# Two-layer sequence trunk with four mixers and a squared-ReLU feed-forward

A Trainium2 kernel in Tile, and a series of changes to it. Each change is traced through the code, then its result is given.

The kernel runs `DEPTH` = 2 layers over 1024 tokens of width 1024: four mixers, an output projection, a layer norm, and a squared-ReLU feed-forward followed by a second layer norm. In the projections and the feed-forward, each fp32 matmul operand is split by `A` and `V` into a hi and a lo F32R tile, and three products per pair accumulate in a PSUM bank that `V` or `A` then empties. The feed-forward goes in eight chunks of 512 columns; most are computed with seven block products in place of eight, and `run` emits the preparation of one step before the matmuls of the step ahead of it. SBUF tiles share slots by tag (8 of `w`, 13 of `z`, 13 of `m`, 2 of `wraw`), and PSUM tiles share the tags `g`, `s`, `t` and `o`. Tracked reads and writes of each tile order the engines and release the slots.

## The inputs

The reference program's inputs, by name, type and shape:

~~~text
x: float32 [1, 1024, 1024]
ln_in_g: float32 [1024]
ln_in_b: float32 [1024]
w_in: float32 [2, 1024, 3328]
conv_w: float32 [2, 4, 256]
conv_b: float32 [2, 256]
rg_wa: float32 [2, 4, 64, 64]
rg_ba: float32 [2, 4, 64]
rg_wx: float32 [2, 4, 64, 64]
rg_bx: float32 [2, 4, 64]
rg_lambda: float32 [2, 256]
ret_norm_g: float32 [2, 256]
hgrn_lb_logits: float32 [2, 256]
hgrn_norm_g: float32 [2, 256]
w_out: float32 [2, 1024, 1024]
ln1_g: float32 [2, 1024]
ln1_b: float32 [2, 1024]
w_up: float32 [2, 1024, 4096]
w_down: float32 [2, 4096, 1024]
ln2_g: float32 [2, 1024]
ln2_b: float32 [2, 1024]
~~~

## The kernel

This version passes the check below. Parts that the changes do not touch are left out, as marked.

~~~python
from contextlib import ExitStack, nullcontext
import numpy as np
import concourse.bass as bass
import concourse.tile as tile
from concourse import mybir
from concourse._compat import with_exitstack
F32 = mybir.dt.float32
F32R = mybir.dt.float32r
BF16 = mybir.dt.bfloat16
U8 = mybir.dt.uint8
I32 = mybir.dt.int32
AF = mybir.ActivationFunctionType
ALU = mybir.AluOpType
AX = mybir.AxisListType
P = 128
S = 1024
DM = 1024
DEPTH = 2
KT = DM // P
NT = S // P
GW = 256
NH = 4
DH = 64
DFF = 4096
LN_EPS = 1e-5
NORM_EPS = 1e-6
GATE_FLOOR = 1e-30
ALPHA = (2 * DEPTH) ** 0.25
LEVELS = (1, 2, 4, 8, 16, 32)
NRAW, NW, NM, NZ = 2, 4, 13, 13
NPG, NPS, NPT, NPO = 3, 2, 2, 1
(A_X, A_G, R_Q, R_K, R_V, R_G, S_Q, S_K, S_V, D_Q, D_F, D_V, D_G) = range(13)
R_CW, R_CB, R_BA, R_BX, R_LAM, R_RG, R_HG, R_LB, N_ROWS = 0, 16, 20, 24, 28, 32, 36, 40, 44
@with_exitstack
def trunk_kernel(ctx, tc, x, ln_in_g, ln_in_b, w_in, conv_w, conv_b, rg_wa, rg_ba, rg_wx, rg_bx, rg_lambda,
                 ret_norm_g, hgrn_lb_logits, hgrn_norm_g, w_out, ln1_g, ln1_b, w_up, w_down, ln2_g, ln2_b,
                 c_ident, c_neg16, c_lmask, c_diag, c_decay, c_rot, c_gam, out, dbg=None):
    nc = tc.nc
    V, A, T = nc.vector, nc.scalar, nc.tensor
    cpool = ctx.enter_context(tc.tile_pool(name="const", bufs=1))
    big = ctx.enter_context(tc.tile_pool(name="big", bufs=1))
    mid = ctx.enter_context(tc.tile_pool(name="mid", bufs=1))
    sm = ctx.enter_context(tc.tile_pool(name="small", bufs=8))
    pg = ctx.enter_context(tc.tile_pool(name="pg", bufs=NPG, space=bass.MemoryType.PSUM))
    pm = ctx.enter_context(tc.tile_pool(name="pm", bufs=1, space=bass.MemoryType.PSUM))
    dpool = ctx.enter_context(tc.tile_pool(name="spill", bufs=1, space=bass.MemoryType.DRAM))
    AHEAD = 3
    FIRST = ((0, 1), (1, 2), (2, 4), (4, 6), (6, 8))
    PROD = lambda s, n: t_m(s, n)
    def t_act(dt, shape, nm):
        return big.tile(shape, dt, tag="act", name=nm, bufs=8)
    def t_raw(nm):
        return big.tile([P, 1024], F32, tag="wraw", name=nm, bufs=NRAW)
    def t_w(nm):
        return big.tile([P, 1024], F32R, tag="w", name=nm, bufs=2 * NW)
    def t_z(shape, nm, dt=F32):
        return big.tile(shape, dt, tag="z", name=nm, bufs=NZ)
    def t_u(dt, shape, nm):
        return big.tile(shape, dt, tag="u", name=nm, bufs=4)
    def t_m(shape, nm):
        return mid.tile(shape, F32, tag="m", name=nm, bufs=NM)
    def t_s(shape, nm):
        return sm.tile(shape, F32, tag="s", name=nm, bufs=10)
    def p_g():
        return pg.tile([P, 512], F32, tag="g", name="pg")
    def p_s():
        return pm.tile([P, 512], F32, tag="s", name="ps", bufs=NPS)
    def p_t():
        return pm.tile([P, 512], F32, tag="t", name="pt", bufs=NPT)
    def p_o():
        return pm.tile([P, 512], F32, tag="o", name="po", bufs=NPO)
    def weave(*gens):
        gens = list(gens)
        while gens:
            gens = [g for g in gens if next(g, g) is not g]
    def boost():
        return tc.high_priority()
    K = {}
    K["eps"] = cpool.tile([P, 1], F32, name="eps")
    K["mv"], K["rs"] = cpool.tile([P, NT, 2], F32, name="mv"), cpool.tile([P, NT], F32, name="rs")
    V.memset(K["eps"], LN_EPS)
    A.activation(t_s([P, 1], "warm"), K["eps"], AF.Sqrt)
    def bcast_rows(vec):
        t = t_z([P, DM], "lnp")
        nc.sync.dma_start(out=t, in_=vec.rearrange("(o d) -> o d", o=1).to_broadcast([P, DM]))
        return t
    def rsqrt_small(var, scale, eps, n, nm):
        ve = t_s([P, n], nm + "ve")
        V.tensor_scalar(out=ve, in0=var, scalar1=scale, scalar2=eps, op0=ALU.mult, op1=ALU.add)
        r, t = t_s([P, n], nm + "r"), t_s([P, n], nm + "t")
        V.tensor_scalar(out=r.bitcast(I32), in0=ve.bitcast(I32), scalar1=1, scalar2=None, op0=ALU.logical_shift_right)
        V.tensor_scalar(out=r.bitcast(I32), in0=r.bitcast(I32), scalar1=-1.0, scalar2=float(0x5F3759DF),
                        op0=ALU.mult, op1=ALU.add)
        for _ in range(3):
            V.tensor_tensor(out=t, in0=r, in1=r, op=ALU.mult)
            V.scalar_tensor_tensor(out=t, in0=t, scalar=-0.5, in1=ve, op0=ALU.mult, op1=ALU.mult)
            V.scalar_tensor_tensor(out=r, in0=t, scalar=1.5, in1=r, op0=ALU.add, op1=ALU.mult)
        return r
    def ln_stats(zs, mv=None, r=None):
        n = len(zs)
        st = t_s([P, n, 2, 6], "lnst")
        mv = t_s([P, n, 2], "lnmv") if mv is None else mv
        for i, z in enumerate(zs):
            for j in range(2):
                V.bn_stats(out=st[:, i, j, :], in_=z[:, 512 * j:512 * j + 512])
            V.bn_aggr(out=mv[:, i, :], in_=st[:, i].rearrange("p a b -> p (a b)"))
        var = mv[:, :, 1]
        ve, t = t_s([P, n], "lnve"), t_s([P, n], "lnt")
        r = t_s([P, n], "lnr") if r is None else r
        A.activation(r, var, AF.Sqrt, bias=K["eps"])
        V.tensor_scalar(out=ve, in0=var, scalar1=LN_EPS, scalar2=-0.5, op0=ALU.add, op1=ALU.mult)
        V.reciprocal(out=r, in_=r)
        V.tensor_tensor(out=t, in0=r, in1=r, op=ALU.mult)
        V.tensor_tensor(out=t, in0=t, in1=ve, op=ALU.mult)
        V.scalar_tensor_tensor(out=r, in0=t, scalar=1.5, in1=r, op0=ALU.add, op1=ALU.mult)
        return mv[:, :, 0], r
    def ln_unit(zs):
        mean, r = ln_stats(zs)
        for i, z in enumerate(zs):
            V.tensor_scalar(out=z, in0=z, scalar1=mean[:, i:i + 1], scalar2=r[:, i:i + 1], op0=ALU.subtract,
                            op1=ALU.mult)
    def ln_full(z, gb, bb, dst, last):
        mean, r = ln_stats([z])
        w = 512 if last else DM
        for o in range(0, DM, w):
            c = slice(o, o + w)
            V.scalar_tensor_tensor(out=z[:, c], in0=z[:, c], scalar=mean, in1=gb[:, c], op0=ALU.subtract, op1=ALU.mult)
            V.scalar_tensor_tensor(out=z[:, c], in0=z[:, c], scalar=r, in1=bb[:, c], op0=ALU.mult, op1=ALU.add)
            nc.sync.dma_start(out=dst[:, c], in_=z[:, c])
    class Act:
        def __init__(self, nm):
            self.hi = [[None] * 2 for _ in range(2)]
            self.lo = [[None] * 2 for _ in range(2)]
            self.nm = nm
        def alloc(self, half, g):
            if self.hi[half][g] is None:
                self.hi[half][g] = t_act(F32R, [P, 4, 512], f"{self.nm}h{half}{g}")
                self.lo[half][g] = t_act(F32R, [P, 4, 512], f"{self.nm}l{half}{g}")
            return self.hi[half][g], self.lo[half][g]
        def get(self, which, kt, half):
            return (self.hi if which == 0 else self.lo)[half][kt // 4][:, kt % 4, :]
    def to_act(act, zs, nt, gcol, bcol, keep=None):
        half, o, n = nt // 4, (nt % 4) * P, len(zs)
        kn = 4 // n
        for g in range(KT // kn):
            pt = p_t().rearrange("p (k c) -> p k c", k=kn)
            k0 = kn * g
            if keep is None:
                h32 = t_m([P, kn, n * P], "h32")
            else:
                h32 = keep[half][k0 // 4][:, k0 % 4:k0 % 4 + kn, o:o + n * P]
            for j in range(kn):
                k = k0 + j
                for i in range(n):
                    T.transpose(pt[:, j, i * P:(i + 1) * P], zs[i][:, k * P:(k + 1) * P], ident)
                if n == 1 and j % 2:
                    V.tensor_scalar(out=h32[:, j, :], in0=pt[:, j, :], scalar1=gcol[:, k:k + 1],
                                    scalar2=bcol[:, k:k + 1], op0=ALU.mult, op1=ALU.add)
                else:
                    A.activation(h32[:, j, :], pt[:, j, :], AF.Identity, scale=gcol[:, k:k + 1], bias=bcol[:, k:k + 1])
            hi, lo = act.alloc(half, k0 // 4)
            hs, ls = [t[:, k0 % 4:k0 % 4 + kn, o:o + n * P] for t in (hi, lo)]
            A.activation(hs, h32, AF.Copy)
            V.tensor_tensor(out=ls, in0=h32, in1=hs.bitcast(F32), op=ALU.subtract)
    def split_w(raw, nm):
        hi, lo = t_w(nm + "h"), t_w(nm + "l")
        with boost():
            A.activation(hi, raw, AF.Copy)
            V.tensor_tensor(out=lo, in0=raw, in1=hi.bitcast(F32), op=ALU.subtract)
        return hi, lo
    def load_cols(w, cols, nm):
        parts = []
        for g in range(2):
            raw = t_raw(nm)
            rv = raw.rearrange("p (k c) -> p k c", k=4)
            o = 0
            for c0, n in cols:
                nc.sync.dma_start(out=rv[:, :, o:o + n],
                                  in_=w[512 * g:512 * g + 512, c0:c0 + n].rearrange("(k p) c -> p k c", p=P))
                o += n
            hi, lo = [t.rearrange("p (k c) -> p k c", k=4) for t in split_w(raw, nm)]
            parts += [(hi[:, k, :], lo[:, k, :]) for k in range(4)]
        return parts
    def load_rows(w, r0, nm):
        raw = t_raw(nm)
        nc.sync.dma_start(out=raw, in_=w[r0:r0 + P, :])
        return split_w(raw, nm)
    def mm3(ps, pairs):
        n = len(pairs)
        for i, ((ah, al), (bh, bl)) in enumerate(pairs):
            T.matmul(ps, ah, bh, start=(i == 0), stop=False)
            T.matmul(ps, ah, bl, start=False, stop=False)
            T.matmul(ps, al, bh, start=False, stop=(i == n - 1))
    def mm3_on(ps, pairs, first):
        n = len(pairs)
        for i, ((ah, al), (bh, bl)) in enumerate(pairs):
            for j, (a, b) in enumerate(((ah, bh), (ah, bl), (al, bh))):
                T.matmul(ps, a, b, start=(first and i == 0 and j == 0), stop=(i == n - 1 and j == 2),
                         skip_group_check=not first)
    def gemm_cm(w, mt, act, half):
        ps = p_g()
        c = slice(mt * P, mt * P + P)
        mm3(ps, [((w[k][0][:, c], w[k][1][:, c]), (act.get(0, k, half), act.get(1, k, half))) for k in range(KT)])
        return ps
    def gemm_tm(ps, w, act, nt):
        half, t = nt // 4, slice((nt % 4) * P, (nt % 4) * P + P)
        mm3(ps, [((act.get(0, k, half)[:, t], act.get(1, k, half)[:, t]), w[k])
                 for k in range(KT)])
    def gemm_tm_pair(w, act, pr):
        ps = p_g().rearrange("p (t c) -> p t c", t=2)
        for i in range(2):
            gemm_tm(ps[:, i, :], w, act, 2 * pr + i)
        return ps
    def rows_to_cols(col, rows):
        n = rows.shape[0]
        pt = p_t()
        T.transpose(pt[:, :n], rows, ident[:n, :n])
        A.activation(col, pt[:, :n], AF.Copy)
    def load_ln_params(nm, g, b, eng):
        g, b = [ap.rearrange("(r p) -> r p", p=P) if len(ap.shape) == 1 else ap.rearrange("l (k p) -> (l k) p", p=P)
                for ap in (g, b)]
        n = g.shape[0]
        rows = t_m([2 * n, P], "lnrow")
        for i, ap in enumerate((g, b)):
            eng.dma_start(out=rows[n * i:n * i + n, :], in_=ap)
        col = cpool.tile([P, 2 * n], F32, name=nm)
        rows_to_cols(col, rows)
        return col[:, :n], col[:, n:]
    def load_params():
# ... lines 230 to 239 left out
        col = cpool.tile([P, N_ROWS], F32, name="pcol")
        rows_to_cols(col, rows)
        lam = col[:, R_LAM:R_LAM + 4]
        cf = cpool.tile([P, 2, 4], F32, name="cf")
# ... lines 244 to 263 left out
        lb = cpool.tile([P, 2, 2, 2], F32, name="lb")
# ... lines 265 to 269 left out
    def seg(s, kt=None):
        return [(s * GW, GW)] if kt is None else [(s * GW + kt * P, P)]
    def proj_d(l, act, vt, gt):
        def spread(dst, ps, pr, fn):
            pv = ps.rearrange("p t (hp h e) -> p t hp h e", hp=2, h=2)
            c0 = 4 * (pr % 2)
            dv = dst[pr // 2][:, c0:c0 + 4].rearrange("p (t par) hp e -> p t par hp e", par=2)
            for par in range(2):
                for h in range(2):
                    fn(dv[DH * h:DH * h + DH, :, par], pv[DH * par:DH * par + DH, :, :, h, :])
        def silu(d, s_):
            A.activation(d, s_, AF.Sigmoid)
            V.tensor_tensor(out=d, in0=s_, in1=d, op=ALU.mult)
# ... lines 283 to 291 left out
    def mixer_d(l, act, vt, gt):
# ... lines 293 to 310 left out
        def unit(hp, half, q, k, f, state):
# ... lines 312 to 315 left out
            def pairs():
                for c in range(8):
                    for h in range(2):
                        yield c, hr[h], slice(c * DH, (c + 1) * DH)
            def scores():
                ps = p_s().rearrange("p (c t) -> p c t", c=8)
                for c, r, cs in pairs():
                    T.matmul(ps[r, c, :], k[r, cs], q[r, cs], start=True, stop=True)
                return ps
            def sums(prod, n):
                ps = p_s()[:, :n]
                T.matmul(ps, K["ones"], prod[:, :n], start=True, stop=True)
                return ps
# ... lines 329 to 391 left out
            if half == 0:
                V.memset(st[:, 0, :], 0.0)
                s_out = sm.tile([P, DH], F32, tag="dso", name="dso", bufs=2)
# ... lines 395 to 434 left out
    def mixer_c(l, act):
        vt = t_u(F32, [P, 8, 256], "cv")
        def proj_v():
            w = load_cols(w_in[l], seg(S_V), "wc")
            for pr in range(4):
                A.activation(vt[:, 2 * pr:2 * pr + 2, :], gemm_tm_pair(w, act, pr), AF.Copy)
# ... lines 441 to 461 left out
        def block(hp, nb, q, k, po):
            L = (nb + 1) * P
            segs = [(0, L)] if L <= 512 else [(512, L), (0, 512)]
            carry = [None, None]
            for (k0, k1) in segs:
# ... lines 467 to 496 left out
                for j in range(n):
                    kb = k0 // P + j
                    for par in range(2):
                        e = (2 * hp + par) * DH
                        T.matmul(po[DH * par:DH * par + DH, (nb % 4) * P:(nb % 4 + 1) * P],
                                 vt[:, kb, e:e + DH], wts[par][:, j * P:(j + 1) * P],
                                 start=(diag and j == 0), stop=(k0 == 0 and j == n - 1))
        def pair(hp, q, k):
            for half in range(2):
                po = p_o()
                for nb in range(4 * half, 4 * half + 4):
                    block(hp, nb, q, k, po)
                A.activation(y[:, hp, half * 512:half * 512 + 512], po, AF.Copy)
# ... lines 510 to 517 left out
        return y
    def proj_b(l, act, which, dst):
        for s in which:
            i = (s - R_Q) % 2
            w = load_cols(w_in[l], seg(s), "wb")
            for pr in range(4):
                ps = gemm_tm_pair(w, act, pr)
                d = dst[pr][:, i]
                if s == R_G:
                    A.activation(d, ps, AF.Sigmoid)
                    V.tensor_tensor(out=d, in0=ps, in1=d, op=ALU.mult)
                else:
                    A.activation(d, ps, AF.Copy)
# ... lines 531 to 543 left out
    def mixer_b(l, qk, vg, y):
        st = sm.tile([P, 2, P], F32, tag="bst", name="bst", bufs=1)
# ... lines 546 to 607 left out
    def proj_a(l, act):
        xs, gs = [], []
        for kt in range(2):
            w = load_cols(w_in[l], seg(A_X, kt) + seg(A_G, kt), "wa")
            xa, g = t_z([P, S], "axa"), t_z([P, S], "ag")
            for half in range(2):
                hs = slice(512 * half, 512 * half + 512)
                A.activation(xa[:, hs], gemm_cm(w, 0, act, half), AF.Copy)
                A.activation(g[:, hs], gemm_cm(w, 1, act, half), AF.Gelu_apprx_tanh)
            xs.append(xa), gs.append(g)
        return xs, gs
    def mixer_a(l, xs, gs, y):
# ... lines 620 to 627 left out
        def pc(row, kt):
            return col[:, row + 2 * l + kt:row + 2 * l + kt + 1]
        def unit(kt, half):
# ... lines 631 to 633 left out
            def cw(w):
                return col[:, R_CW + 8 * l + 2 * w + kt:R_CW + 8 * l + 2 * w + kt + 1]
# ... lines 636 to 660 left out
            if half == 0:
                hs[kt] = sm.tile([P, 1], F32, tag="ahs", name="ahs", bufs=2)
# ... lines 663 to 667 left out
    def cload(nm, ap, dt=F32):
        K[nm] = cpool.tile(list(ap.shape), dt, name=nm)
        if dt == F32:
            nc.scalar.dma_start(out=K[nm], in_=ap)
        else:
            t = t_m(list(ap.shape), "c32")
            nc.scalar.dma_start(out=t, in_=ap)
            V.tensor_copy(K[nm], t)
    spill = dpool.tile([NT, P, DM], F32, name="spill")
    resid = dpool.tile([NT, P, DM], F32, name="resid")
    def residual_rows(g, b):
        r = bcast_rows(g), bcast_rows(b)
        for t in r:
            V.tensor_scalar(out=t, in0=t, scalar1=ALPHA, scalar2=None, op0=ALU.mult)
        return r
    def residual(z, gb, bb):
        V.tensor_tensor(out=z, in0=z, in1=gb, op=ALU.mult)
        V.tensor_tensor(out=z, in0=z, in1=bb, op=ALU.add)
    def residual_spilled(g, b):
        r = t_u(F32, [P, 2, DM], "rgb")
        for i, v in enumerate((g, b)):
            nc.gpsimd.dma_start(out=r[:, i], in_=v.rearrange("(o d) -> o d", o=1).to_broadcast([P, DM]))
        V.tensor_scalar(out=r, in0=r, scalar1=ALPHA, scalar2=None, op0=ALU.mult)
        for nt in range(NT):
            for j in range(2):
                c = slice(512 * j, 512 * j + 512)
                t = t_m([P, 512], "rs")
                nc.gpsimd.dma_start(out=t, in_=spill[nt][:, c])
                residual(t, r[:, 0, c], r[:, 1, c])
                nc.gpsimd.dma_start(out=resid[nt][:, c], in_=t)
    act = Act("x0")
    zs = [t_z([P, DM], "z") for _ in range(NT)]
    def load_x(nt):
        nc.sync.dma_start(out=zs[nt], in_=x[0, nt * P:(nt + 1) * P, :])
    ident = cpool.tile([P, P], F32, name="ident")
# ... lines 703 to 725 left out
    K["ones"] = cpool.tile([P, P], F32, name="ones")
# ... lines 727 to 734 left out
    K["zero"] = cpool.tile([P, 1], F32, name="zero")
    V.memset(K["zero"], 0.0)
    for l in range(DEPTH):
# ... lines 738 to 743 left out
        ys[2] = mixer_c(l, act)
        qk = [t_z([P, 2, 2, 256], f"bqk{i}") for i in range(4)]
        proj_b(l, act, (R_Q, R_K), qk)
        rotary(qk)
        vg = [t_z([P, 2, 2, 256], f"bvg{i}") for i in range(4)]
        proj_b(l, act, (R_V,), vg)
        xs, gs = proj_a(l, act)
        ys[0] = t_u(F32, [P, 2, S], "ya")
        with boost():
            mixer_a(l, xs, gs, ys[0])
        proj_b(l, act, (R_G,), vg)
        ya = Act("y")
        def split_y(g, t0, n):
            half, o = t0 // 512, t0 % 512
            hi, lo = ya.alloc(half, g // 2)
            ks = slice(2 * (g % 2), 2 * (g % 2) + 2)
            src = ys[g][:, :, t0:t0 + n]
            A.activation(hi[:, ks, o:o + n], src, AF.Copy)
            V.tensor_tensor(out=lo[:, ks, o:o + n], in0=src, in1=hi[:, ks, o:o + n].bitcast(F32), op=ALU.subtract)
        for half in range(2):
            for g in (3, 2, 0):
                split_y(g, 512 * half, 512)
        ys[1] = t_u(F32, [P, 2, S], "yb")
        with boost():
            for pr, _ in enumerate(mixer_b(l, qk, vg, ys[1])):
                split_y(1, 256 * pr, 256)
        if dbg is not None and l == dbg[0]:
            for g in range(4):
                nc.sync.dma_start(out=dbg[1][g], in_=ys[g])
        KOUT = (3, 2, 0, 1)
        def load_out(n):
            got = {}
            for i, j in enumerate(KOUT):
                raw = t_raw("wo").rearrange("p (k c) -> p k c", k=2)
                nc.sync.dma_start(out=raw, in_=w_out[l][256 * j:256 * j + 256, 512 * n:512 * n + 512].rearrange(
                    "(k p) c -> p k c", p=P))
                with boost():
                    if n == 1 and i >= 2:
                        hl = [[mid.tile([P, 512], F32R, tag="m", name="wo", bufs=NM) for _ in range(2)] for _ in range(2)]
                        for k in range(2):
                            A.activation(hl[0][k], raw[:, k], AF.Copy)
                            V.tensor_tensor(out=hl[1][k], in0=raw[:, k], in1=hl[0][k].bitcast(F32), op=ALU.subtract)
                    else:
                        hl = [t_w("wo") if i < 2 else t_z([P, 1024], "wo", F32R) for _ in range(2)]
                        hl = [t.rearrange("p (k c) -> p k c", k=2) for t in hl]
                        A.activation(hl[0], raw, AF.Copy)
                        V.tensor_tensor(out=hl[1], in0=raw, in1=hl[0].bitcast(F32), op=ALU.subtract)
                        hl = [[t[:, k] for k in range(2)] for t in hl]
                got[j] = hl
            return got
        wo = [load_out(0)]
        zs = []
        for nt in range(NT):
            z = t_z([P, DM], "z")
            nc.sync.dma_start(out=z, in_=resid[nt])
            zs.append(z)
        gb, bb = residual_rows(ln1_g[l], ln1_b[l])
        act = Act("m")
        mv, rs = K["mv"], K["rs"]
        keep = [[t_u(F32, [P, 4, 512], f"f{h}{g}") for g in range(2)] for h in range(2)]
        wo.append(load_out(1))
        for n in range(2):
            for nt in range(NT):
                t = slice((nt % 4) * P, (nt % 4) * P + P)
                ps = p_g()
                mm3(ps, [((ya.get(0, 2 * j + k, nt // 4)[:, t], ya.get(1, 2 * j + k, nt // 4)[:, t]),
                          (wo[n][j][0][k], wo[n][j][1][k])) for j in KOUT for k in range(2)])
                zc = zs[nt][:, 512 * n:512 * n + 512]
                V.tensor_tensor(out=zc, in0=zc, in1=ps, op=ALU.add)
                if n == 1 and nt % 2:
                    pair = slice(nt - 1, nt + 1)
                    mean, r = ln_stats(zs[pair], mv[:, pair, :], rs[:, pair])
                    nb = t_s([P, 2], "lnnb")
                    V.scalar_tensor_tensor(out=nb, in0=mean, scalar=-1.0, in1=r, op0=ALU.mult, op1=ALU.mult)
                    zu = [t_z([P, DM], "zu") for _ in range(2)]
                    for i in range(2):
                        A.activation(zu[i], zs[nt - 1 + i], AF.Identity, scale=r[:, i:i + 1], bias=nb[:, i:i + 1])
                    to_act(act, zu, nt - 1, *[c[:, 8 * l:8 * l + 8] for c in ln1], keep)
        nxt = Act("x") if l + 1 < DEPTH else None
        NCH = DFF // 512
        def t_wf(nm):
            return big.tile([P, 2, 512], F32, tag="w", name=nm, bufs=2 * NW)
        class Quarter:
            def __init__(self, nm, parts):
                if parts:
                    self.parts = [t_m([P, 512], nm) for _ in range(2)]
                    self.ops = self.parts
                else:
                    t = t_wf(nm)
                    self.parts = [t[:, f] for f in range(2)]
                    self.ops = [t]
            def by(self, fn, *others):
                if len(self.ops) == 1 and all(isinstance(o, Quarter) is False or len(o.ops) == 1 for o in others):
                    fn(self.ops[0], *[o.ops[0] if isinstance(o, Quarter) else o for o in others])
                else:
                    for f in range(2):
                        fn(self.parts[f], *[o.parts[f] if isinstance(o, Quarter) else o[:, f] for o in others])
        def square(q):
            q.by(lambda t: A.activation(t, t, AF.Relu))
            q.by(lambda t: A.activation(t, t, AF.Square))
        def sub(out, x, y):
            V.tensor_tensor(out=out, in0=x, in1=y, op=ALU.subtract)
        def add(out, x, y):
            V.tensor_tensor(out=out, in0=x, in1=y, op=ALU.add)
        def run(steps):
            steps[0][0]()
            for i, (_, work) in enumerate(steps):
                if i + 1 < len(steps):
                    steps[i + 1][0]()
                work()
        def up_plain(c):
            base = [[Quarter(f"u{i}{j}", True) for j in range(2)] for i in range(2)]
            wu = [None, None]
            for j, half in ((0, 0), (1, 0), (0, 1), (1, 1)):
                if wu[j] is None:
                    wu[j] = load_cols(w_up[l], [(c * 512 + j * 256, 256)], "wu")
                for f in range(2):
                    u = base[half][j].parts[f]
                    A.activation(u, gemm_cm(wu[j], f, act, half), AF.Relu)
                    A.activation(u, u, AF.Square)
            return base
        sd = [[dpool.tile([P, 4, 512], F32R, name=f"sd{l}{i}{p}") for p in range(2)] for i in range(4)]
        def sums_of_input():
            (f11, f12), (f21, f22) = keep
            for j in range(2):
                v11, v12, v21, v22 = [t[:, 2 * j:2 * j + 2, :] for t in (f11, f12, f21, f22)]
                def put(i, src):
                    hi, lo = [t_z([P, 2, 512], f"sx{p}", F32R) for p in range(2)]
                    A.activation(hi, src, AF.Copy)
                    sub(lo, src, hi.bitcast(F32))
                    for p, t in enumerate((hi, lo)):
                        nc.gpsimd.dma_start(out=sd[i][p][:, 2 * j:2 * j + 2, :], in_=t)
                add(v22, v21, v22)
                put(0, v22)
                sub(v22, v22, v11)
                put(1, v22)
                sub(v21, v11, v21)
                put(2, v21)
                sub(v12, v12, v22)
                put(3, v12)
        def fetch(i, alloc):
            ts = [alloc(F32R, [P, 4, 512], f"s{i}{p}") for p in range(2)]
            for p in range(2):
                nc.gpsimd.dma_start(out=ts[p], in_=sd[i][p])
            return ts
        def act_pair(half, g):
            return [act.hi[half][g], act.lo[half][g]]
        def up_steps(c, fixed, moving, done):
# ... lines 892 to 894 left out
            def load(j, k):
                t = t_raw(f"wu{j}{k}").rearrange("p (k c) -> p k c", k=4) if j == 0 else t_z([P, 4, 256], f"wu{j}{k}")
                r0, c0 = 512 * j, c * 512 + 256 * k
                nc.sync.dma_start(out=t, in_=w_up[l][r0:r0 + 512, c0:c0 + 256].rearrange("(k p) c -> p k c", p=P))
                b[j, k] = t
            def split(t):
                hi, lo = split_w(t.rearrange("p k c -> p (k c)"), "wu")
                op["w"] = [v.rearrange("p (k c) -> p k c", k=4) for v in (hi, lo)]
            def prods(w, xs, banks, first):
                for f in range(2):
                    fs = slice(f * P, f * P + P)
                    mm3_on(banks[f], [((w[0][:, k, fs], w[1][:, k, fs]), (xs[0][:, k, :], xs[1][:, k, :]))
                                      for k in range(4)], first)
            def ev(fn):
                for f in range(2):
                    fn(f)
            def step(prep, xs, banks, first, after):
                w = []
                def p_():
                    prep()
                    w.append(op["w"])
                def r_():
                    prods(w[0], xs(), banks(), first)
                    after()
                return p_, r_
            def t_new(i, j):
                base[i][j] = Quarter(f"u{i}{j}", False)
                return base[i][j].parts
            def p1():
                for jk in ((0, 0), (0, 1), (1, 1), (1, 0)):
                    load(*jk)
                split(b[0, 0])
            def p5():
                sub(b[0, 0], b[0, 1], b[0, 0])
                split(b[0, 0])
            def p6():
                sub(b[0, 0], b[1, 1], b[0, 0])
                split(b[0, 0])
            def p7():
                sub(b[0, 1], b[1, 1], b[0, 1])
                split(b[0, 1])
            def p4():
                sub(b[1, 0], b[1, 0], b[0, 0])
                split(b[1, 0])
            def a1():
                t = t_new(0, 0)
                ev(lambda f: A.activation(t[f], x[f], AF.Copy))
            def a5():
                t = t_new(1, 1)
                ev(lambda f: A.activation(t[f], y[f], AF.Copy))
                moving[0] = fetch(3, t_act)
            def a6():
                t = t_new(0, 1)
                ev(lambda f: A.activation(t[f], x[f], AF.Copy))
            def sum_square(i, j, banks):
                t = base[i][j].parts
                ev(lambda f: add(t[f], t[f], banks[f]))
                square(base[i][j])
                done(i, j)
            def a3():
                if c + 1 < NCH:
                    moving[0] = fetch(0, t_act)
                sum_square(0, 1, y)
            def a4():
                t = t_new(1, 0)
                ev(lambda f: A.activation(t[f], x[f], AF.Relu))
                base[1][0].by(lambda t: A.activation(t, t, AF.Square))
                done(1, 0)
            def fresh(banks, *allocs):
                def f_():
                    banks.extend(a() for a in allocs)
                    return banks
                return f_
            return base, [
                step(p1, lambda: act_pair(0, 0), fresh(x, p_g, p_g), True, a1),
                step(p5, lambda: moving[0], fresh(y, p_t, p_t), True, a5),
                step(p6, lambda: fixed[0], lambda: x, False, a6),
                step(lambda: split(b[1, 0]), lambda: act_pair(0, 1), fresh(z_, p_g, p_o), True, lambda: sum_square(0, 0, z_)),
                step(p7, lambda: fixed[1], lambda: x, False, lambda: sum_square(1, 1, x)),
                step(lambda: split(b[1, 1]), lambda: moving[0], lambda: y, False, a3),
                step(p4, lambda: act_pair(1, 1), lambda: x, False, a4)]
        def down_steps(c, base):
            def t_v(nm):
                return t_wf(nm) if c == 0 else t_z([P, 2, 512], nm)
            b, op, s_ = {}, {}, []
            x, y = [], []
            def load(j, k):
                t = t_raw(f"wd{j}{k}").rearrange("p (f d) -> p f d", f=2) if j == 0 else t_v(f"wd{j}{k}")
                r0 = c * 512 + 256 * j
                nc.sync.dma_start(out=t, in_=w_down[l][r0:r0 + 256, 512 * k:512 * k + 512].rearrange("(f p) d -> p f d", p=P))
                b[j, k] = t
            def prep(a, w):
                av = []
                for f in range(2):
                    hi, lo = [mid.tile([P, 512], F32R, tag="m", name=f"sa{p}", bufs=NM) for p in range(2)]
                    src = a.parts[f] if isinstance(a, Quarter) else a[:, f]
                    A.activation(hi, src, AF.Copy)
                    sub(lo, src, hi.bitcast(F32))
                    av.append((hi, lo))
                hi, lo = split_w(w.rearrange("p f d -> p (f d)"), "wd")
                op["a"], op["w"] = av, [v.rearrange("p (f d) -> p f d", f=2) for v in (hi, lo)]
            def step(pre, operands, bank, first, *sums):
                got = []
                def p_():
                    pre()
                    prep(*operands())
                    got.append((op["a"], op["w"]))
                def r_():
                    a, w = got[0]
                    if not x:
                        x.extend((p_s(), p_s(), p_t(), p_t()))
                    for i in range(4):
                        t = slice(i * P, i * P + P)
                        if bank == "y" and first:
                            y.append(p_g() if i < 3 else p_o())
                        ps = x[i] if bank == "x" else y[i] if bank == "y" else p_g()
                        mm3_on(ps, [((a[f][0][:, t], a[f][1][:, t]), (w[0][:, f, :], w[1][:, f, :])) for f in range(2)], first)
                        for th, d in sums:
                            zc = zs[4 * th + i][:, 512 * d:512 * d + 512]
                            add(zc, zc, ps)
                return p_, r_
            def loads():
                for jk in ((0, 0), (1, 0), (0, 1), (1, 1)):
                    load(*jk)
            def p5():
                s_.append(t_v("s1"))
                base[1][0].by(lambda u, v, s: add(s, u, v), base[1][1], s_[0])
                sub(b[0, 0], b[0, 1], b[0, 0])
            def p6():
                base[0][0].by(lambda u, s: sub(s, s, u), s_[0])
                sub(b[0, 0], b[1, 1], b[0, 0])
            def p3():
                base[0][1].by(lambda u, s: sub(u, u, s), s_[0])
            def p7():
                base[1][0].by(lambda u, v: sub(u, v, u), base[0][0])
                sub(b[0, 1], b[1, 1], b[0, 1])
            def p4():
                sub(b[1, 0], b[1, 0], b[0, 0])
            nop = lambda: None
            return [
                step(loads, lambda: (base[0][0], b[0, 0]), "x", True, (0, 0)),
                step(nop, lambda: (base[0][1], b[1, 0]), "f", True, (0, 0)),
                step(p5, lambda: (s_[0], b[0, 0]), "y", True, (1, 1)),
                step(p6, lambda: (s_[0], b[0, 0]), "x", False, (0, 1)),
                step(p3, lambda: (base[0][1], b[1, 1]), "y", False, (0, 1)),
                step(p7, lambda: (base[1][0], b[0, 1]), "x", False, (1, 1)),
                step(p4, lambda: (base[1][1], b[1, 0]), "x", False, (1, 0))]
        def last_down(c, us):
            if nxt is None:
                gb, bb = bcast_rows(ln2_g[l]), bcast_rows(ln2_b[l])
            ws = []
            for i in range(4):
                r0 = c * 512 + i * P
                if i == 2:
                    raw = t_raw("wd")
                    nc.sync.dma_start(out=raw, in_=w_down[l][r0:r0 + P, :])
                    hi, lo = [t_z([P, 1024], f"wd{p}", F32R) for p in range(2)]
                    A.activation(hi, raw, AF.Copy)
                    sub(lo, raw, hi.bitcast(F32))
                    ws.append((hi, lo))
                else:
                    ws.append(load_rows(w_down[l], r0, "wd"))
            for nt in range(NT):
                t = slice(nt * P, nt * P + P)
                for n in range(2):
                    ps = p_g()
                    o = slice(n * 512, n * 512 + 512)
                    mm3(ps, [((us[i][0][:, f, t], us[i][1][:, f, t]), (ws[2 * i + f][0][:, o], ws[2 * i + f][1][:, o]))
                             for i in range(2) for f in range(2)])
                    zc = zs[nt][:, o]
                    with boost() if nxt is None and nt == NT - 1 else nullcontext():
                        V.tensor_tensor(out=zc, in0=zc, in1=ps, op=ALU.add)
                if nxt is None:
                    with boost() if nt == NT - 1 else nullcontext():
                        ln_full(zs[nt], gb, bb, out[0, nt * P:(nt + 1) * P, :], nt == NT - 1)
                elif nt % 2:
                    zp = zs[nt - 1:nt + 1]
                    ln_unit(zp)
                    to_act(nxt, zp, nt - 1, *[c[:, 8 * l:8 * l + 8] for c in ln2])
                    for i in range(2):
                        nc.sync.dma_start(out=spill[nt - 1 + i], in_=zp[i])
        base = up_plain(0)
        for i, z in enumerate(zs):
            V.scalar_tensor_tensor(out=z, in0=z, scalar=mv[:, i, 0:1], in1=gb, op0=ALU.subtract, op1=ALU.mult)
            V.scalar_tensor_tensor(out=z, in0=z, scalar=rs[:, i:i + 1], in1=bb, op0=ALU.mult, op1=ALU.add)
        sums_of_input()
        moving = [None]
        fixed = [fetch(1, t_u), fetch(2, t_u)]
        moving[0] = fetch(0, t_act)
        steps = down_steps(0, base)
        for c in range(1, NCH - 1):
            base, up = up_steps(c, fixed, moving, lambda i, j: None)
            steps += up + down_steps(c, base)
        us = []
        def done(i, j):
            if not us:
                us.extend([(t_u(F32R, [P, 2, S], "uh"), t_u(F32R, [P, 2, S], "ul")) for _ in range(2)])
            t, cols = base_last[i][j], slice(i * 512, i * 512 + 512)
            for f in range(2):
                hi, lo = us[j][0][:, f, cols], us[j][1][:, f, cols]
                A.activation(hi, t.parts[f], AF.Copy)
                sub(lo, t.parts[f], hi.bitcast(F32))
        base_last, up = up_steps(NCH - 1, fixed, moving, done)
# ... lines 1098 to 1101 left out
def constants():
# ... lines 1103 to 1107 left out
    for n, m in enumerate(LEVELS):
        kb, qb = i[:, None] // m, i[None, :] // m
        lm[:, n, :] = np.tile((qb % 2 == 1) & (kb == qb - 1), (2, 1))
    lm[:, 0, :32] = np.tile(i[:, None] == 2 * i[None, :32], (2, 1))
    lm[:, 1, :] = np.tile((i[:, None, None, None] == 4 * i[None, None, :16, None] + i[None, :2, None, None])
                          & (i[None, None, None, :2] >= 0), (2, 1, 1, 1)).reshape(P, DH)
    diag = np.tile(np.eye(DH, dtype=f32), (2, 1))
# ... lines 1115 to 1135 left out
_INS = ['x', 'ln_in_g', 'ln_in_b', 'w_in', 'conv_w', 'conv_b', 'rg_wa', 'rg_ba', 'rg_wx', 'rg_bx', 'rg_lambda',
        'ret_norm_g', 'hgrn_lb_logits', 'hgrn_norm_g', 'w_out', 'ln1_g', 'ln1_b', 'w_up', 'w_down', 'ln2_g', 'ln2_b']
_OUTS = [((1, S, DM), 'float32')]
TCARGS = dict(schedule_with_timeline_sim=True)
def kernel(**inputs):
# ... lines 1141 to 1146 left out
    for name, a in given.items():
        arrays[f"in_{name}_dram"] = a
        args.append(nc.dram_tensor(f"in_{name}_dram", a.shape, mybir.dt.from_np(a.dtype), kind="ExternalInput").ap())
    for i, (shape, dtype) in enumerate(_OUTS):
        dt = mybir.dt.from_np(np.dtype(dtype))
        args.append(nc.dram_tensor(f"out_{i}_dram", shape, dt, kind="ExternalOutput").ap())
# ... lines 1153 to 1157 left out
~~~

## The check

Each version is built for the chip and then run in the instruction-level simulator with its race detector on. The run must end, and the outputs must be finite and agree with the reference within bounds. A version can fail by a data race (a PSUM bank conflict among them), a semaphore race, a deadlock, NaN or inf, wrong values, a read of memory that it has not written, or a refusal by the build. The simulator fills memory that was never written with NaN and refuses most reads of bytes that still belong to an earlier tile. Tile gives a tile its slot at its first write; tiles of one tag take their slots in the order in which the code first writes them, while other ready work may be reordered; a deadlock over slots is found when the kernel is built.

## Change 1, to the kernel above

~~~diff
--- before.py
+++ after.py
@@ -119,14 +119,22 @@
         for i, z in enumerate(zs):
             V.tensor_scalar(out=z, in0=z, scalar1=mean[:, i:i + 1], scalar2=r[:, i:i + 1], op0=ALU.subtract,
                             op1=ALU.mult)
-    def ln_full(z, gb, bb, dst, last):
+    def ln_full(z, gb, bb, dst, last, eng):
         mean, r = ln_stats([z])
-        w = 512 if last else DM
-        for o in range(0, DM, w):
-            c = slice(o, o + w)
-            V.scalar_tensor_tensor(out=z[:, c], in0=z[:, c], scalar=mean, in1=gb[:, c], op0=ALU.subtract, op1=ALU.mult)
-            V.scalar_tensor_tensor(out=z[:, c], in0=z[:, c], scalar=r, in1=bb[:, c], op0=ALU.mult, op1=ALU.add)
-            nc.sync.dma_start(out=dst[:, c], in_=z[:, c])
+        if last:
+            for i in range(2):
+                c = slice(512 * i, 512 * i + 512)
+                V.scalar_tensor_tensor(out=z[:, c], in0=z[:, c], scalar=mean, in1=gb[:, c], op0=ALU.subtract,
+                                       op1=ALU.mult)
+                V.scalar_tensor_tensor(out=z[:, c], in0=z[:, c], scalar=r, in1=bb[:, c], op0=ALU.mult, op1=ALU.add)
+                nc.sync.dma_start(out=dst[:, c], in_=z[:, c])
+        else:
+            nb = t_s([P, 1], "lnnb")
+            V.scalar_tensor_tensor(out=nb, in0=mean, scalar=-1.0, in1=r, op0=ALU.mult, op1=ALU.mult)
+            A.activation(z, z, AF.Identity, scale=r, bias=nb)
+            eng.tensor_tensor(out=z, in0=z, in1=gb, op=ALU.mult)
+            nc.gpsimd.tensor_tensor(out=z, in0=z, in1=bb, op=ALU.add)
+            nc.sync.dma_start(out=dst, in_=z)
     class Act:
         def __init__(self, nm):
             self.hi = [[None] * 2 for _ in range(2)]
@@ -770,28 +778,6 @@
         if dbg is not None and l == dbg[0]:
             for g in range(4):
                 nc.sync.dma_start(out=dbg[1][g], in_=ys[g])
-        KOUT = (3, 2, 0, 1)
-        def load_out(n):
-            got = {}
-            for i, j in enumerate(KOUT):
-                raw = t_raw("wo").rearrange("p (k c) -> p k c", k=2)
-                nc.sync.dma_start(out=raw, in_=w_out[l][256 * j:256 * j + 256, 512 * n:512 * n + 512].rearrange(
-                    "(k p) c -> p k c", p=P))
-                with boost():
-                    if n == 1 and i >= 2:
-                        hl = [[mid.tile([P, 512], F32R, tag="m", name="wo", bufs=NM) for _ in range(2)] for _ in range(2)]
-                        for k in range(2):
-                            A.activation(hl[0][k], raw[:, k], AF.Copy)
-                            V.tensor_tensor(out=hl[1][k], in0=raw[:, k], in1=hl[0][k].bitcast(F32), op=ALU.subtract)
-                    else:
-                        hl = [t_w("wo") if i < 2 else t_z([P, 1024], "wo", F32R) for _ in range(2)]
-                        hl = [t.rearrange("p (k c) -> p k c", k=2) for t in hl]
-                        A.activation(hl[0], raw, AF.Copy)
-                        V.tensor_tensor(out=hl[1], in0=raw, in1=hl[0].bitcast(F32), op=ALU.subtract)
-                        hl = [[t[:, k] for k in range(2)] for t in hl]
-                got[j] = hl
-            return got
-        wo = [load_out(0)]
         zs = []
         for nt in range(NT):
             z = t_z([P, DM], "z")
@@ -801,16 +787,15 @@
         act = Act("m")
         mv, rs = K["mv"], K["rs"]
         keep = [[t_u(F32, [P, 4, 512], f"f{h}{g}") for g in range(2)] for h in range(2)]
-        wo.append(load_out(1))
-        for n in range(2):
+        for cqs in ((0, 1), (2,), (3,)):
+            ws = [load_cols(w_out[l], [(cq * 256, 256)], "wo") for cq in cqs]
             for nt in range(NT):
-                t = slice((nt % 4) * P, (nt % 4) * P + P)
-                ps = p_g()
-                mm3(ps, [((ya.get(0, 2 * j + k, nt // 4)[:, t], ya.get(1, 2 * j + k, nt // 4)[:, t]),
-                          (wo[n][j][0][k], wo[n][j][1][k])) for j in KOUT for k in range(2)])
-                zc = zs[nt][:, 512 * n:512 * n + 512]
-                V.tensor_tensor(out=zc, in0=zc, in1=ps, op=ALU.add)
-                if n == 1 and nt % 2:
+                for i, cq in enumerate(cqs):
+                    ps = p_g()[:, :256]
+                    gemm_tm(ps, ws[i], ya, nt)
+                    zc = zs[nt][:, cq * 256:cq * 256 + 256]
+                    V.tensor_tensor(out=zc, in0=zc, in1=ps, op=ALU.add)
+                if cqs[-1] == 3 and nt % 2:
                     pair = slice(nt - 1, nt + 1)
                     mean, r = ln_stats(zs[pair], mv[:, pair, :], rs[:, pair])
                     nb = t_s([P, 2], "lnnb")
@@ -1066,7 +1051,8 @@
                         V.tensor_tensor(out=zc, in0=zc, in1=ps, op=ALU.add)
                 if nxt is None:
                     with boost() if nt == NT - 1 else nullcontext():
-                        ln_full(zs[nt], gb, bb, out[0, nt * P:(nt + 1) * P, :], nt == NT - 1)
+                        ln_full(zs[nt], gb, bb, out[0, nt * P:(nt + 1) * P, :], nt == NT - 1,
+                                nc.gpsimd if nt % 2 else V)
                 elif nt % 2:
                     zp = zs[nt - 1:nt + 1]
                     ln_unit(zp)
~~~

The output projection takes `w_out` in 256-column quarters through `load_cols` instead of `load_out`, and non-final `ln_full` rows are normalised on the scalar engine, then scaled on `nc.gpsimd` or `V` and shifted on `nc.gpsimd`. Two things are to be checked: whether the `w` slots cover the two quarters held in `ws` at once, and whether `load_cols` yields row blocks in the order in which `gemm_tm` reads `ya`.

`load_cols` calls `split_w` twice per quarter, and each call takes two `t_w` tiles, so a quarter holds four `w` tiles. The pass with `cqs` = (0, 1) holds eight, and `bufs=2 * NW` is 8. Its sixteen products need no later `w` tile, and each `ps` is freed by its own add into `zc`. Quarters 2 and 3 are first written after those products in code order and need four slots each, so the slots suffice.

Entry 4g + k of the list from `load_cols` holds rows 512g + 128k onward, which is row block 4g + k. `split_y` puts mixer g at `g // 2` and `2 * (g % 2)`, which `get` returns as blocks 2g and 2g + 1, the rows from 256g. `gemm_tm` pairs equal indices over `range(KT)`, so the order matches. In this loop `ln_stats` runs only when `cqs[-1] == 3`, with all 1024 columns added.

In `ln_full`, `scale=r` with `bias=nb` = -mean·r gives (z - mean)·r. Multiplying by `gb` and adding `bb` follows on SBUF tiles that `nc.gpsimd` can reach.

Verdict: it passes the check.

Result: the version passed the check.

## Change 2, on top of change 1

~~~diff
--- before.py
+++ after.py
@@ -77,7 +77,6 @@
         return tc.high_priority()
     K = {}
     K["eps"] = cpool.tile([P, 1], F32, name="eps")
-    K["mv"], K["rs"] = cpool.tile([P, NT, 2], F32, name="mv"), cpool.tile([P, NT], F32, name="rs")
     V.memset(K["eps"], LN_EPS)
     A.activation(t_s([P, 1], "warm"), K["eps"], AF.Sqrt)
     def bcast_rows(vec):
@@ -96,17 +95,15 @@
             V.scalar_tensor_tensor(out=t, in0=t, scalar=-0.5, in1=ve, op0=ALU.mult, op1=ALU.mult)
             V.scalar_tensor_tensor(out=r, in0=t, scalar=1.5, in1=r, op0=ALU.add, op1=ALU.mult)
         return r
-    def ln_stats(zs, mv=None, r=None):
+    def ln_stats(zs):
         n = len(zs)
-        st = t_s([P, n, 2, 6], "lnst")
-        mv = t_s([P, n, 2], "lnmv") if mv is None else mv
+        st, mv = t_s([P, n, 2, 6], "lnst"), t_s([P, n, 2], "lnmv")
         for i, z in enumerate(zs):
             for j in range(2):
                 V.bn_stats(out=st[:, i, j, :], in_=z[:, 512 * j:512 * j + 512])
             V.bn_aggr(out=mv[:, i, :], in_=st[:, i].rearrange("p a b -> p (a b)"))
         var = mv[:, :, 1]
-        ve, t = t_s([P, n], "lnve"), t_s([P, n], "lnt")
-        r = t_s([P, n], "lnr") if r is None else r
+        ve, r, t = t_s([P, n], "lnve"), t_s([P, n], "lnr"), t_s([P, n], "lnt")
         A.activation(r, var, AF.Sqrt, bias=K["eps"])
         V.tensor_scalar(out=ve, in0=var, scalar1=LN_EPS, scalar2=-0.5, op0=ALU.add, op1=ALU.mult)
         V.reciprocal(out=r, in_=r)
@@ -785,7 +782,6 @@
             zs.append(z)
         gb, bb = residual_rows(ln1_g[l], ln1_b[l])
         act = Act("m")
-        mv, rs = K["mv"], K["rs"]
         keep = [[t_u(F32, [P, 4, 512], f"f{h}{g}") for g in range(2)] for h in range(2)]
         for cqs in ((0, 1), (2,), (3,)):
             ws = [load_cols(w_out[l], [(cq * 256, 256)], "wo") for cq in cqs]
@@ -796,25 +792,17 @@
                     zc = zs[nt][:, cq * 256:cq * 256 + 256]
                     V.tensor_tensor(out=zc, in0=zc, in1=ps, op=ALU.add)
                 if cqs[-1] == 3 and nt % 2:
-                    pair = slice(nt - 1, nt + 1)
-                    mean, r = ln_stats(zs[pair], mv[:, pair, :], rs[:, pair])
-                    nb = t_s([P, 2], "lnnb")
-                    V.scalar_tensor_tensor(out=nb, in0=mean, scalar=-1.0, in1=r, op0=ALU.mult, op1=ALU.mult)
-                    zu = [t_z([P, DM], "zu") for _ in range(2)]
-                    for i in range(2):
-                        A.activation(zu[i], zs[nt - 1 + i], AF.Identity, scale=r[:, i:i + 1], bias=nb[:, i:i + 1])
-                    to_act(act, zu, nt - 1, *[c[:, 8 * l:8 * l + 8] for c in ln1], keep)
+                    ln_unit(zs[nt - 1:nt + 1])
+                    to_act(act, zs[nt - 1:nt + 1], nt - 1, *[c[:, 8 * l:8 * l + 8] for c in ln1], keep)
         nxt = Act("x") if l + 1 < DEPTH else None
         NCH = DFF // 512
-        def t_wf(nm):
-            return big.tile([P, 2, 512], F32, tag="w", name=nm, bufs=2 * NW)
         class Quarter:
             def __init__(self, nm, parts):
                 if parts:
                     self.parts = [t_m([P, 512], nm) for _ in range(2)]
                     self.ops = self.parts
                 else:
-                    t = t_wf(nm)
+                    t = big.tile([P, 2, 512], F32, tag="w", name=nm, bufs=2 * NW)
                     self.parts = [t[:, f] for f in range(2)]
                     self.ops = [t]
             def by(self, fn, *others):
@@ -959,12 +947,10 @@
                 step(lambda: split(b[1, 1]), lambda: moving[0], lambda: y, False, a3),
                 step(p4, lambda: act_pair(1, 1), lambda: x, False, a4)]
         def down_steps(c, base):
-            def t_v(nm):
-                return t_wf(nm) if c == 0 else t_z([P, 2, 512], nm)
             b, op, s_ = {}, {}, []
-            x, y = [], []
+            x = []
             def load(j, k):
-                t = t_raw(f"wd{j}{k}").rearrange("p (f d) -> p f d", f=2) if j == 0 else t_v(f"wd{j}{k}")
+                t = t_raw(f"wd{j}{k}").rearrange("p (f d) -> p f d", f=2) if j == 0 else t_z([P, 2, 512], f"wd{j}{k}")
                 r0 = c * 512 + 256 * j
                 nc.sync.dma_start(out=t, in_=w_down[l][r0:r0 + 256, 512 * k:512 * k + 512].rearrange("(f p) d -> p f d", p=P))
                 b[j, k] = t
@@ -990,9 +976,7 @@
                         x.extend((p_s(), p_s(), p_t(), p_t()))
                     for i in range(4):
                         t = slice(i * P, i * P + P)
-                        if bank == "y" and first:
-                            y.append(p_g() if i < 3 else p_o())
-                        ps = x[i] if bank == "x" else y[i] if bank == "y" else p_g()
+                        ps = x[i] if bank == "x" else p_g()
                         mm3_on(ps, [((a[f][0][:, t], a[f][1][:, t]), (w[0][:, f, :], w[1][:, f, :])) for f in range(2)], first)
                         for th, d in sums:
                             zc = zs[4 * th + i][:, 512 * d:512 * d + 512]
@@ -1002,7 +986,7 @@
                 for jk in ((0, 0), (1, 0), (0, 1), (1, 1)):
                     load(*jk)
             def p5():
-                s_.append(t_v("s1"))
+                s_.append(t_z([P, 2, 512], "s1"))
                 base[1][0].by(lambda u, v, s: add(s, u, v), base[1][1], s_[0])
                 sub(b[0, 0], b[0, 1], b[0, 0])
             def p6():
@@ -1019,9 +1003,9 @@
             return [
                 step(loads, lambda: (base[0][0], b[0, 0]), "x", True, (0, 0)),
                 step(nop, lambda: (base[0][1], b[1, 0]), "f", True, (0, 0)),
-                step(p5, lambda: (s_[0], b[0, 0]), "y", True, (1, 1)),
+                step(p5, lambda: (s_[0], b[0, 0]), "f", True, (1, 1), (0, 1)),
                 step(p6, lambda: (s_[0], b[0, 0]), "x", False, (0, 1)),
-                step(p3, lambda: (base[0][1], b[1, 1]), "y", False, (0, 1)),
+                step(p3, lambda: (base[0][1], b[1, 1]), "f", True, (0, 1)),
                 step(p7, lambda: (base[1][0], b[0, 1]), "x", False, (1, 1)),
                 step(p4, lambda: (base[1][1], b[1, 0]), "x", False, (1, 0))]
         def last_down(c, us):
@@ -1060,9 +1044,8 @@
                     for i in range(2):
                         nc.sync.dma_start(out=spill[nt - 1 + i], in_=zp[i])
         base = up_plain(0)
-        for i, z in enumerate(zs):
-            V.scalar_tensor_tensor(out=z, in0=z, scalar=mv[:, i, 0:1], in1=gb, op0=ALU.subtract, op1=ALU.mult)
-            V.scalar_tensor_tensor(out=z, in0=z, scalar=rs[:, i:i + 1], in1=bb, op0=ALU.mult, op1=ALU.add)
+        for z in zs:
+            residual(z, gb, bb)
         sums_of_input()
         moving = [None]
         fixed = [fetch(1, t_u), fetch(2, t_u)]
~~~

Layer norm one now normalises `zs` in place without `mv`, `rs` or `zu`, and `down_steps` drops the `y` banks and takes its tiles from `t_z`. Two things are to be checked: whether the `p5` and `p3` products, each in its own bank, still reach every block of `zs` that needs them, and whether the `z` slots cover `wd10`, `wd11`, `s1` and the next chunk's loads beside `zs`.

The `p5` step now reads `"f", True, (1, 1), (0, 1)`, and the `p3` step reads `"f", True, (0, 1)`. For each of four row tiles `r_` takes a fresh `p_g()`, starts it, and adds it to every listed block. In the version it starts from, block (0, 1) received the two products summed in one `y` bank. It now receives them in two adds, and (1, 1) still receives `p5` once. The `x` banks keep their steps, so every block gets the same terms.

`zs` holds 8 `z` slots; `wd10`, `wd11` and `s1` make 11, and the two `load(1, k)` tiles of the next `up_steps` make 13, which is `NZ`. Before these, `gb` and `bb` have their last read in `residual`, and the `sx` pairs theirs in the `nc.gpsimd` DMAs, none of which waits on later code.

In place, `ln_unit` leaves (z - mean)·r in `zs`. `to_act` transposes that, and `residual` after `up_plain` applies `gb` and `bb`, which is the value the removed loop formed from `mv` and `rs`.

Verdict: it passes the check.

Result: the version passed the check.

## Change 3, on top of change 2

~~~diff
--- before.py
+++ after.py
@@ -796,13 +796,15 @@
                     to_act(act, zs[nt - 1:nt + 1], nt - 1, *[c[:, 8 * l:8 * l + 8] for c in ln1], keep)
         nxt = Act("x") if l + 1 < DEPTH else None
         NCH = DFF // 512
+        def t_wf(nm):
+            return big.tile([P, 2, 512], F32, tag="w", name=nm, bufs=2 * NW)
         class Quarter:
             def __init__(self, nm, parts):
                 if parts:
                     self.parts = [t_m([P, 512], nm) for _ in range(2)]
                     self.ops = self.parts
                 else:
-                    t = big.tile([P, 2, 512], F32, tag="w", name=nm, bufs=2 * NW)
+                    t = t_wf(nm)
                     self.parts = [t[:, f] for f in range(2)]
                     self.ops = [t]
             def by(self, fn, *others):
@@ -947,10 +949,12 @@
                 step(lambda: split(b[1, 1]), lambda: moving[0], lambda: y, False, a3),
                 step(p4, lambda: act_pair(1, 1), lambda: x, False, a4)]
         def down_steps(c, base):
+            def t_v(nm):
+                return t_wf(nm) if c == 0 else t_z([P, 2, 512], nm)
             b, op, s_ = {}, {}, []
             x = []
             def load(j, k):
-                t = t_raw(f"wd{j}{k}").rearrange("p (f d) -> p f d", f=2) if j == 0 else t_z([P, 2, 512], f"wd{j}{k}")
+                t = t_raw(f"wd{j}{k}").rearrange("p (f d) -> p f d", f=2) if j == 0 else t_v(f"wd{j}{k}")
                 r0 = c * 512 + 256 * j
                 nc.sync.dma_start(out=t, in_=w_down[l][r0:r0 + 256, 512 * k:512 * k + 512].rearrange("(f p) d -> p f d", p=P))
                 b[j, k] = t
@@ -986,7 +990,7 @@
                 for jk in ((0, 0), (1, 0), (0, 1), (1, 1)):
                     load(*jk)
             def p5():
-                s_.append(t_z([P, 2, 512], "s1"))
+                s_.append(t_v("s1"))
                 base[1][0].by(lambda u, v, s: add(s, u, v), base[1][1], s_[0])
                 sub(b[0, 0], b[0, 1], b[0, 0])
             def p6():
~~~

It adds `t_wf`, uses it in `Quarter`, and through `t_v` moves the first chunk's `wd10`, `wd11` and `s1` from tag `z` to tag `w`. Two things are to be checked: whether the eight `w` slots cover these tiles beside the `split_w` pairs of two overlapping steps, and whether `s1` from `t_wf` has the shape and type that `Quarter.by` and `prep` index.

Chunk zero's `base` comes from `up_plain`, whose quarters are `t_m` parts, so no `Quarter` holds a `w` slot during `down_steps(0, base)`. The `wu` pairs of `up_plain` are last read by its own matmuls. That leaves `wd10`, `wd11`, `s1` and the `split_w` pairs. `run` emits a step's preparation before the previous step's work, so two pairs overlap: 3 + 4 = 7 of 8 slots. `s1` is last read in the `p3` preparation, `wd11` in `p7`, and `wd10` in the split of `p4`. The four quarters of chunk 1 start after that, and four quarters with two pairs fill 8. From chunk 1 on, `t_v` returns `t_z` tiles.

`t_wf` returns `[P, 2, 512]` F32, the same shape and type that `t_z` gave. `base[1][0].ops` has two entries, so `by` takes the loop and indexes `s1` as `o[:, f]`; `prep` reads `a[:, f]`. The `wd` tiles rearrange to 1024 columns, which is the shape of `t_w`. `t_wf` is defined ahead of both users.

Verdict: it passes the check.

Result: the version passed the check.

## Change 4, on top of change 2

~~~diff
--- before.py
+++ after.py
@@ -796,6 +796,8 @@
                     to_act(act, zs[nt - 1:nt + 1], nt - 1, *[c[:, 8 * l:8 * l + 8] for c in ln1], keep)
         nxt = Act("x") if l + 1 < DEPTH else None
         NCH = DFF // 512
+        def t_wf(nm):
+            return big.tile([P, 2, 512], F32, tag="w", name=nm, bufs=2 * NW)
         class Quarter:
             def __init__(self, nm, parts):
                 if parts:
@@ -947,10 +949,12 @@
                 step(lambda: split(b[1, 1]), lambda: moving[0], lambda: y, False, a3),
                 step(p4, lambda: act_pair(1, 1), lambda: x, False, a4)]
         def down_steps(c, base):
+            def t_v(nm):
+                return t_wf(nm) if c == 0 else t_z([P, 2, 512], nm)
             b, op, s_ = {}, {}, []
             x = []
             def load(j, k):
-                t = t_raw(f"wd{j}{k}").rearrange("p (f d) -> p f d", f=2) if j == 0 else t_z([P, 2, 512], f"wd{j}{k}")
+                t = t_raw(f"wd{j}{k}").rearrange("p (f d) -> p f d", f=2) if j == 0 else t_v(f"wd{j}{k}")
                 r0 = c * 512 + 256 * j
                 nc.sync.dma_start(out=t, in_=w_down[l][r0:r0 + 256, 512 * k:512 * k + 512].rearrange("(f p) d -> p f d", p=P))
                 b[j, k] = t
@@ -986,7 +990,7 @@
                 for jk in ((0, 0), (1, 0), (0, 1), (1, 1)):
                     load(*jk)
             def p5():
-                s_.append(t_z([P, 2, 512], "s1"))
+                s_.append(t_v("s1"))
                 base[1][0].by(lambda u, v, s: add(s, u, v), base[1][1], s_[0])
                 sub(b[0, 0], b[0, 1], b[0, 0])
             def p6():
~~~

It adds `t_wf` and `t_v` so that `wd10`, `wd11` and `s1` of chunk zero use tag `w`, while `Quarter` keeps its own `big.tile` call. Two things are to be checked: whether tiles from `t_wf` and from `Quarter` agree in tag, size and `bufs`, and whether each `w` slot is released before a later first write in code order needs it.

`t_wf` returns `big.tile([P, 2, 512], F32, tag="w", name=nm, bufs=2 * NW)`, and the line kept in `Quarter` has the same pool, shape, type, tag and `bufs`. Both take 2 × 512 × 4 = 4096 bytes per partition, as does the `[P, 1024]` tile of `t_w`. All three draw on one set of eight equal slots.

The down steps of chunk zero, after the last matmuls of `up_plain` free its `wu` pairs, write tag `w` in this order: `wd10`, `wd11`, pair 0, pair 1, `s1`, pair 2. Eight slots reach the first tile of pair 2, and the ninth tile takes a slot of pair 0. The matmuls that read pair 0 are emitted by `run` before the preparation of step 2 and need nothing from it. Each later pair likewise follows the work of the step two ahead of it.

`s1` ends in the `sub` of `p3`, `wd11` in that of `p7`, and `wd10` in the split of `p4`. All of these precede the first quarter of chunk 1, where four quarters and two pairs make eight. No first write waits on a reader that comes after it.

Verdict: it passes the check.

Result: the version passed the check.

## Change 5, to the kernel above

~~~diff
--- before.py
+++ after.py
@@ -1005,9 +1005,7 @@
                         x.extend((p_s(), p_s(), p_t(), p_t()))
                     for i in range(4):
                         t = slice(i * P, i * P + P)
-                        if bank == "y" and first:
-                            y.append(p_g() if i < 3 else p_o())
-                        ps = x[i] if bank == "x" else y[i] if bank == "y" else p_g()
+                        ps = x[i] if bank == "x" else p_g()
                         mm3_on(ps, [((a[f][0][:, t], a[f][1][:, t]), (w[0][:, f, :], w[1][:, f, :])) for f in range(2)], first)
                         for th, d in sums:
                             zc = zs[4 * th + i][:, 512 * d:512 * d + 512]
~~~

In `down_steps`, every step whose bank is not `x` now takes a fresh `p_g()` tile, and the list `y` is no longer filled, while the step table stays as printed. Two things are to be checked: whether the three `g` slots serve every product of these steps in turn, and whether the `p3` step, with `first` False, finds in its bank the partial sums of the `p5` step.

`r_` takes one `p_g()` per row tile, runs `mm3_on` into it, and adds it into `zs`. The `"f"` step and the two `"y"` steps make four products each, twelve per chunk, over `NPG` = 3 slots. A bank's last access is its own `add`, which waits on nothing later, so the slots come free in turn.

The `p5` step has `first` True and drops its four tiles after adding them to (1, 1). The `p3` step is `"y", False`, so `start` is False in every matmul of its four fresh tiles. The Trainium skill (PSUM — Partial Sum Buffer) states that such a matmul adds to the element where its written bit is set, and earlier products set those bits. The first matmul of `p3` therefore reads a new `pg` tile that nothing has written, over bytes that still belong to an earlier `pg` tile. That read is refused.

A second fault lies behind it: no bank now carries the `p5` product of a row tile on to its add into block (0, 1). It shows only in the later `add`. A chip would compute wrong sums.

Verdict: it reads memory that it has not written, or goes out of bounds.

Result: the version read memory that it had not written, or went out of bounds.

~~~text
RuntimeError: Attempt to read data for psum tensor pg_6498 (id: 316) accessed memory that's potentially conflicting with
  - pg_6417 (line 65, id: 313)
~~~

## Change 6, to the kernel above

~~~diff
--- before.py
+++ after.py
@@ -801,16 +801,15 @@
         act = Act("m")
         mv, rs = K["mv"], K["rs"]
         keep = [[t_u(F32, [P, 4, 512], f"f{h}{g}") for g in range(2)] for h in range(2)]
-        wo.append(load_out(1))
-        for n in range(2):
+        for cqs in ((0, 1), (2,), (3,)):
+            ws = [load_cols(w_out[l], [(cq * 256, 256)], "wo") for cq in cqs]
             for nt in range(NT):
-                t = slice((nt % 4) * P, (nt % 4) * P + P)
-                ps = p_g()
-                mm3(ps, [((ya.get(0, 2 * j + k, nt // 4)[:, t], ya.get(1, 2 * j + k, nt // 4)[:, t]),
-                          (wo[n][j][0][k], wo[n][j][1][k])) for j in KOUT for k in range(2)])
-                zc = zs[nt][:, 512 * n:512 * n + 512]
-                V.tensor_tensor(out=zc, in0=zc, in1=ps, op=ALU.add)
-                if n == 1 and nt % 2:
+                for i, cq in enumerate(cqs):
+                    ps = p_g()[:, :256]
+                    gemm_tm(ps, ws[i], ya, nt)
+                    zc = zs[nt][:, cq * 256:cq * 256 + 256]
+                    V.tensor_tensor(out=zc, in0=zc, in1=ps, op=ALU.add)
+                if cqs[-1] == 3 and nt % 2:
                     pair = slice(nt - 1, nt + 1)
                     mean, r = ln_stats(zs[pair], mv[:, pair, :], rs[:, pair])
                     nb = t_s([P, 2], "lnnb")
~~~

The projection loop now loads `w_out` in 256-column quarters with `load_cols` and multiplies with `gemm_tm`, while `load_out` and `wo = [load_out(0)]` stay in place. Two things are to be checked: whether the tiles written by `load_out(0)`, which no matmul reads, release their `w` and `z` slots for `ws`, `zs`, `gb` and `bb`, and whether the row order of `ws` matches that of `ya`.

`load_out(0)` writes four `t_w` tiles in its first two turns and four `t_z` tiles in its last two. Each hi tile is read once, by the subtraction that makes its lo tile, and a lo tile has no reader. A release waits only for a tile's own accessors, so all eight come free when the subtractions end, and these wait only on the `w_out` loads, the hi copies and slots that earlier code frees. Tag `z` then sees 4 + 8 `zs` + `gb` + `bb` = 14 against 13, so `bb` waits for one subtraction. Afterwards `zs`, `gb`, `bb` and two `zu` make 12. Tag `w` sees 4 + 8 = 12 against 8, and the last four tiles of `ws` take the freed slots. No wait points forward.

`load_cols` puts rows 512g + 128k at entry 4g + k. `split_y` puts mixer g at blocks 2g and 2g + 1, and `load_out` itself takes rows `256 * j` for blocks `2 * j + k`. `gemm_tm` pairs entry k with block k for all eight. Three passes fill 1024 columns before `cqs[-1] == 3` lets `ln_stats` read a finished pair.

Verdict: it passes the check.

Result: the version passed the check.
